# New home for the gathered expert inputs, and a new order for the vector engine's prologue to each layer's experts

A Trainium2 kernel in raw Bass, reviewed for correctness before it was run.

## The reference

~~~python
import jax, jax.numpy as jnp
from jax import lax
import numpy as np
D_MODEL = 1024
BATCH = 1
SEQ = 256
DEPTH = 2
DEC_BATCH = 8
DEC_SEQ = 4
PAST_LEN = 2048
PAGE_SIZE = 128
N_MIXERS = 2
N_CONV_LAYERS = (DEPTH + N_MIXERS - 1) // N_MIXERS
N_RET_LAYERS = DEPTH // N_MIXERS
CONV_DIM = D_MODEL
CONV_WIDTH = 3
RET_HEADS = 4
RET_DK = D_MODEL // RET_HEADS
RET_DV = 2 * RET_DK
RET_CHUNK = 128
ROPE_BASE = 10000.0
N_MEM = 256
XA_HEADS = 4
XA_DIM = D_MODEL // XA_HEADS
XA_WIDTH = XA_HEADS * XA_DIM
N_GROUPS = 4
EXPERTS_PER_GROUP = 8
N_EXPERTS = N_GROUPS * EXPERTS_PER_GROUP
TOP_K_IN_GROUP = 2
EXPERT_FF = 256
EPS = 1e-6
CONV_MIX_W = 3 * CONV_DIM
CONV_IN = CONV_MIX_W + XA_WIDTH
CONV_OUT_IN = CONV_DIM + XA_WIDTH
RET_MIX_W = 2 * RET_HEADS * RET_DK + 2 * RET_HEADS * RET_DV
RET_IN = RET_MIX_W + XA_WIDTH
RET_OUT_IN = RET_HEADS * RET_DV + XA_WIDTH
kernel_name = 'hybrid_conv_retention_hmoe_step'
def rmsnorm(x, g):
    xf = x.astype(jnp.float32)
    y = xf * lax.rsqrt(jnp.mean(xf * xf, axis=-1, keepdims=True) + EPS) * g.astype(jnp.float32)
    return y.astype(x.dtype)
def rotary(x, pos):
    half = x.shape[-1] // 2
    inv = ROPE_BASE ** (-jnp.arange(half, dtype=jnp.float32) / half)
    ang = pos.astype(jnp.float32)[:, None] * inv[None, :]
    cos = jnp.cos(ang)[None, :, None, :]
    sin = jnp.sin(ang)[None, :, None, :]
    x1, x2 = x[..., :half], x[..., half:]
    return jnp.concatenate([x1 * cos - x2 * sin, x1 * sin + x2 * cos], axis=-1)
def causal_conv(u, state, w):
    T = u.shape[1]
    full = jnp.concatenate([state.astype(u.dtype), u], axis=1)
    y = sum(w[k].astype(u.dtype) * full[:, k:k + T] for k in range(CONV_WIDTH))
    return y, full[:, T:]
def conv_mixer(z, state, w):
    b_gate = z[..., :CONV_DIM]
    c_gate = z[..., CONV_DIM:2 * CONV_DIM]
    v = z[..., 2 * CONV_DIM:3 * CONV_DIM]
    y, new_state = causal_conv(c_gate * v, state, w)
    return b_gate * y, new_state
def retention_scan(q, k, v, s0, log_g):
    B, T = q.shape[0], q.shape[1]
    L = RET_CHUNK if T % RET_CHUNK == 0 else T
    n = T // L
    idx = jnp.arange(L)
    diff = idx[:, None] - idx[None, :]
    decay = jnp.where(diff[None] >= 0,
                      jnp.exp(jnp.maximum(diff, 0)[None].astype(jnp.float32) * log_g[:, None, None]),
                      0.0)
    inner = jnp.exp((idx + 1).astype(jnp.float32)[:, None] * log_g[None, :])
    tail = jnp.exp((L - 1 - idx).astype(jnp.float32)[:, None] * log_g[None, :])
    full = jnp.exp(L * log_g)
    def to_chunks(a):
        return jnp.moveaxis(a.reshape((B, n, L) + a.shape[2:]), 1, 0)
    def step(s, qkv):
        qc, kc, vc = qkv
        scores = jnp.einsum('blhd,bmhd->bhlm', qc, kc) * decay[None]
        o_intra = jnp.einsum('bhlm,bmhe->blhe', scores, vc)
        o_cross = jnp.einsum('blhd,bhde->blhe', qc, s) * inner[None, :, :, None]
        s_new = full[None, :, None, None] * s + jnp.einsum(
            'blhd,blhe->bhde', kc * tail[None, :, :, None], vc)
        return s_new, o_intra + o_cross
    s_fin, o = lax.scan(step, s0, (to_chunks(q), to_chunks(k), to_chunks(v)))
    o = jnp.moveaxis(o, 0, 1).reshape(B, T, RET_HEADS, RET_DV)
    return o, s_fin
def retention_mixer(z, state, pos, gn_g):
    B, T = z.shape[0], z.shape[1]
    qd = RET_HEADS * RET_DK
    vd = RET_HEADS * RET_DV
    q = z[..., :qd].reshape(B, T, RET_HEADS, RET_DK).astype(jnp.float32)
    k = z[..., qd:2 * qd].reshape(B, T, RET_HEADS, RET_DK).astype(jnp.float32)
    v = z[..., 2 * qd:2 * qd + vd].reshape(B, T, RET_HEADS, RET_DV).astype(jnp.float32)
    g = z[..., 2 * qd + vd:2 * qd + 2 * vd].astype(jnp.float32)
    q = rotary(q, pos)
    k = rotary(k, pos) * (RET_DK ** -0.5)
    log_g = jnp.log1p(-jnp.exp2(-5.0 - jnp.arange(RET_HEADS, dtype=jnp.float32)))
    o, s_new = retention_scan(q, k, v, state.astype(jnp.float32), log_g)
    mu = jnp.mean(o, axis=-1, keepdims=True)
    var = jnp.mean(jnp.square(o - mu), axis=-1, keepdims=True)
    o = ((o - mu) * lax.rsqrt(var + EPS)).reshape(B, T, vd) * gn_g.astype(jnp.float32)
    return (jax.nn.silu(g) * o).astype(z.dtype), s_new
def cross_attn(q, mem_k, mem_v):
    B, T = q.shape[0], q.shape[1]
    s = jnp.einsum('bthd,bmhd->bhtm', q.astype(jnp.float32), mem_k.astype(jnp.float32)) * (XA_DIM ** -0.5)
    p = jax.nn.softmax(s, axis=-1)
    o = jnp.einsum('bhtm,bmhd->bthd', p, mem_v.astype(jnp.float32))
    return o.reshape(B, T, XA_WIDTH).astype(q.dtype)
def hier_moe(h, w_group, w_router, w_gate_up, w_down):
    def one_seq(hs):
        hf = hs.astype(jnp.float32)
        lg = hf @ w_group.astype(jnp.float32)
        pg = jax.nn.softmax(lg, axis=-1)
        g = jnp.argmax(lg, axis=-1)
        pg_sel = jnp.take_along_axis(pg, g[:, None], axis=1)[:, 0]
        le = (hf @ w_router.astype(jnp.float32)).reshape(-1, N_GROUPS, EXPERTS_PER_GROUP)
        sel = jnp.take_along_axis(le, g[:, None, None], axis=1)[:, 0]
        pe = jax.nn.softmax(sel, axis=-1)
        topv, topi = lax.top_k(pe, TOP_K_IN_GROUP)
        wts = topv / jnp.sum(topv, axis=-1, keepdims=True) * pg_sel[:, None]
        eidx = g[:, None] * EXPERTS_PER_GROUP + topi
        gate = jnp.sum(jax.nn.one_hot(eidx, N_EXPERTS, dtype=jnp.float32) * wts[..., None], axis=1)
        gu = jnp.einsum('td,edf->tef', hs, w_gate_up)
        act = jax.nn.silu(gu[..., :EXPERT_FF]) * gu[..., EXPERT_FF:] * gate[..., None].astype(hs.dtype)
        return jnp.einsum('tef,efd->td', act, w_down)
    return lax.map(one_seq, h)
def trunk(x, pos, conv_states, ret_states, mem_ks, mem_vs, norm_mix, norm_ffn, conv_w_in, conv_w,
          conv_w_out, ret_w_in, ret_gn, ret_w_out, moe_w_group, moe_w_router, moe_w_gate_up,
          moe_w_down, final_norm):
    B, T = x.shape[0], x.shape[1]
    new_conv, new_ret = [], []
    for i in range(DEPTH):
        h = rmsnorm(x, norm_mix[i])
        j = i // N_MIXERS
        if i % N_MIXERS == 0:
            z = h @ conv_w_in[j]
            mix, ns = conv_mixer(z[..., :CONV_MIX_W], conv_states[j], conv_w[j])
            new_conv.append(ns)
            q_x = z[..., CONV_MIX_W:]
            w_out = conv_w_out[j]
        else:
            z = h @ ret_w_in[j]
            mix, ns = retention_mixer(z[..., :RET_MIX_W], ret_states[j], pos, ret_gn[j])
            new_ret.append(ns)
            q_x = z[..., RET_MIX_W:]
            w_out = ret_w_out[j]
        xa = cross_attn(q_x.reshape(B, T, XA_HEADS, XA_DIM), mem_ks[i], mem_vs[i])
        x = x + jnp.concatenate([mix, xa], axis=-1) @ w_out
        x = x + hier_moe(rmsnorm(x, norm_ffn[i]), moe_w_group[i], moe_w_router[i],
                         moe_w_gate_up[i], moe_w_down[i])
    return rmsnorm(x, final_norm), jnp.stack(new_conv), jnp.stack(new_ret)
def setup_inputs(seed: int = 0) -> dict:
    key = jax.random.key(seed)
    ks = jax.random.split(key, 24)
    f32 = jnp.float32
    def nrm(k, shape, scale):
        return jax.random.normal(k, shape, f32) * scale
    return {
        'x_prompt': nrm(ks[0], (BATCH, SEQ, D_MODEL), 1.0),
        'x_sample': nrm(ks[1], (DEC_BATCH, DEC_SEQ, D_MODEL), 1.0),
        'state_conv': nrm(ks[2], (N_CONV_LAYERS, DEC_BATCH, CONV_WIDTH - 1, CONV_DIM), 1.0),
        'state_ret': nrm(ks[3], (N_RET_LAYERS, DEC_BATCH, RET_HEADS, RET_DK, RET_DV), 0.25),
        'cache_mem_k': nrm(ks[4], (DEPTH, DEC_BATCH, N_MEM, XA_HEADS, XA_DIM), 1.0),
        'cache_mem_v': nrm(ks[5], (DEPTH, DEC_BATCH, N_MEM, XA_HEADS, XA_DIM), 1.0),
        'mem_prompt': nrm(ks[6], (BATCH, N_MEM, D_MODEL), 1.0),
        'norm_mix': 1.0 + nrm(ks[7], (DEPTH, D_MODEL), 0.02),
        'norm_ffn': 1.0 + nrm(ks[8], (DEPTH, D_MODEL), 0.02),
        'mem_norm': 1.0 + nrm(ks[9], (DEPTH, D_MODEL), 0.02),
        'w_mem_kv': nrm(ks[10], (DEPTH, D_MODEL, 2 * XA_WIDTH), D_MODEL ** -0.5),
        'conv_w_in': nrm(ks[11], (N_CONV_LAYERS, D_MODEL, CONV_IN), D_MODEL ** -0.5),
        'conv_w': nrm(ks[12], (N_CONV_LAYERS, CONV_WIDTH, CONV_DIM), CONV_WIDTH ** -0.5),
        'conv_w_out': nrm(ks[13], (N_CONV_LAYERS, CONV_OUT_IN, D_MODEL), CONV_OUT_IN ** -0.5),
        'ret_w_in': nrm(ks[14], (N_RET_LAYERS, D_MODEL, RET_IN), D_MODEL ** -0.5),
        'ret_gn': 1.0 + nrm(ks[15], (N_RET_LAYERS, RET_HEADS * RET_DV), 0.02),
        'ret_w_out': nrm(ks[16], (N_RET_LAYERS, RET_OUT_IN, D_MODEL), RET_OUT_IN ** -0.5),
        'moe_w_group': nrm(ks[17], (DEPTH, D_MODEL, N_GROUPS), D_MODEL ** -0.5),
        'moe_w_router': nrm(ks[18], (DEPTH, D_MODEL, N_EXPERTS), D_MODEL ** -0.5),
        'moe_w_gate_up': nrm(ks[19], (DEPTH, N_EXPERTS, D_MODEL, 2 * EXPERT_FF), D_MODEL ** -0.5),
        'moe_w_down': nrm(ks[20], (DEPTH, N_EXPERTS, EXPERT_FF, D_MODEL), EXPERT_FF ** -0.5),
        'final_norm': 1.0 + nrm(ks[21], (D_MODEL,), 0.02),
    }
def reference(x_prompt, x_sample, state_conv, state_ret, cache_mem_k, cache_mem_v, mem_prompt,
              norm_mix, norm_ffn, mem_norm, w_mem_kv, conv_w_in, conv_w, conv_w_out, ret_w_in,
              ret_gn, ret_w_out, moe_w_group, moe_w_router, moe_w_gate_up, moe_w_down, final_norm):
    B = x_prompt.shape[0]
    mk, mv = [], []
    for i in range(DEPTH):
        kv = rmsnorm(mem_prompt, mem_norm[i]) @ w_mem_kv[i]
        mk.append(kv[..., :XA_WIDTH].reshape(B, N_MEM, XA_HEADS, XA_DIM))
        mv.append(kv[..., XA_WIDTH:].reshape(B, N_MEM, XA_HEADS, XA_DIM))
    mem_k_prompt = jnp.stack(mk)
    mem_v_prompt = jnp.stack(mv)
    pos_prompt = jnp.arange(SEQ, dtype=jnp.int32)
    pos_sample = PAST_LEN + jnp.arange(DEC_SEQ, dtype=jnp.int32)
    conv0 = [jnp.zeros((B, CONV_WIDTH - 1, CONV_DIM), x_prompt.dtype) for _ in range(N_CONV_LAYERS)]
    ret0 = [jnp.zeros((B, RET_HEADS, RET_DK, RET_DV), jnp.float32) for _ in range(N_RET_LAYERS)]
    y_prompt, conv_prompt, ret_prompt = trunk(
        x_prompt, pos_prompt, conv0, ret0,
        [mem_k_prompt[i] for i in range(DEPTH)], [mem_v_prompt[i] for i in range(DEPTH)],
        norm_mix, norm_ffn, conv_w_in, conv_w, conv_w_out, ret_w_in, ret_gn, ret_w_out,
        moe_w_group, moe_w_router, moe_w_gate_up, moe_w_down, final_norm)
    y_sample, conv_sample, ret_sample = trunk(
        x_sample, pos_sample,
        [state_conv[j] for j in range(N_CONV_LAYERS)], [state_ret[j] for j in range(N_RET_LAYERS)],
        [cache_mem_k[i] for i in range(DEPTH)], [cache_mem_v[i] for i in range(DEPTH)],
        norm_mix, norm_ffn, conv_w_in, conv_w, conv_w_out, ret_w_in, ret_gn, ret_w_out,
        moe_w_group, moe_w_router, moe_w_gate_up, moe_w_down, final_norm)
    return (y_prompt, y_sample, conv_prompt, conv_sample, ret_prompt, ret_sample, mem_k_prompt, mem_v_prompt)
_drawn_inputs = setup_inputs
def setup_inputs(seed=0):
    import zlib
    import numpy as np
    out = dict(_drawn_inputs(seed))
    spreads = {}
    factors = {'mem_norm': 2.768, 'ret_gn': 3.099, 'final_norm': 2.752}
    for name, (base, spread) in spreads.items():
        noise = np.random.default_rng([zlib.crc32(name.encode()), seed]).standard_normal(out[name].shape)
        drawn = base * np.exp(spread * noise) if base else spread * noise
        out[name] = __import__('jax').numpy.asarray(drawn.astype(out[name].dtype))
    for name, factor in factors.items():
        out[name] = (out[name] * factor).astype(out[name].dtype)
    return out
~~~

## The kernel before

This version passed the check below.

Parts that the change does not touch are left out, as marked.

~~~python
from contextlib import ExitStack
import numpy as np
import concourse.bass as bass
from concourse import mybir
F32 = mybir.dt.float32
I32 = mybir.dt.int32
U32 = mybir.dt.uint32
ALU = mybir.AluOpType
ACT = mybir.ActivationFunctionType
AX = mybir.AxisListType
P = 128
D = 1024
KD = D // P
TP, NB, NS = 256, 8, 4
TD = NB * NS
T = TP + TD
PAST = 2048
NM = 256
H = 4
DV = 512
FF = 256
NE, NG = 32, 4
EPG = NE // NG
EPS = 1e-6
SLOT = 4096
R = 7
SPILL = 6
FILL = 1
CAP = 32
PASSES = -(-T // CAP)
PK = 4
PACKS = NE // PK
SPILL_PE = {"picked": 1, "gate_up": 2, "gates_turned": 3, "act_turned": 4, "rows": 5}
SPILL_DVE = {"began": 1, "selected": 2, "gated": 3, "xt_out": 7, "gates_out": 8, "silu": 9, "act": 10,
             "actT_out": 11, "rows_out": 13, "added": 21}
STEP_PE, STEP_DVE = 13, 20
FIRST = ((0, 2), (2, 4), (4, 8))
PIECE = (0, 0, 1, 1, 2, 2, 2, 2)
BIG = 3.0e38
BLK = [(0, 128), (128, 128), (256, 32)]
LOGG = [float(np.log1p(-np.exp2(-5.0 - h))) for h in range(H)]
SEQ_A = ([("kv0", c) for c in range(4)] + [("cin", c) for c in range(8)] + [("kc0", c) for c in range(4)]
         + [("vc0", c) for c in range(4)] + [("cout", c) for c in range(4)])
MEMORY_IN = {1: 1, 3: 2, 5: 3}
# ... lines 45 to 54 left out
HOLD = 3
RIN_BLOCKS = (2, 3, 5, 6, 8, 9, 11, 12)
SEQ_B = ([("rin", 0)]
# ... lines 58 to 60 left out
SEQ = SEQ_A + pack_sequence(0) + SEQ_B + pack_sequence(1)
EXTRA = {("gu", (0, 1, 1)): 0, ("gu", (0, 1, 2)): 4, ("gu", (1, 1, 1)): 1, ("gu", (1, 1, 2)): 2, ("gu", (1, 1, 3)): 3,
# ... lines 63 to 65 left out
LOADED_AHEAD_OF = {("gu", (0, 1, 0)): (("gu", (0, 1, 1)), ("gu", (0, 0, 3))), ("gu", (0, 1, 3)): (("gu", (0, 1, 2)),),
# ... lines 67 to 70 left out
HELD_BEFORE = {("dn", (1, 2, 1)): ("gu", (1, 1, 1)), ("gu", (1, 3, 0)): ("gu", (1, 1, 2)),
               ("dn", (0, 2, 1)): ("gu", (0, 1, 1)), ("dn", (0, 2, 0)): ("gu", (0, 1, 2))}
SPLIT = ("gu", (1, 2, 0))
RING = [name for name in SEQ if name not in EXTRA]
for held in range(HOLD + 1):
    RING.insert(RING.index(("rin", 0)) + 1 + R * held, ("held", held))
AT = {name: n for n, name in enumerate(RING)}
LOADS = {name: sum(1 for m in range(n % R, n + 1, R) if RING[m][0] != "held") for n, name in enumerate(RING)}
SPILL_AT = {("dn", (l, PACKS - 1, 1)): l for l in range(2)}
# ... lines 80 to 96 left out
CC, NCC = constant_columns()
PC, NPC = parameter_columns()
def build(nc, a):
    with ExitStack() as ctx:
        def sb(name, words, dt=F32):
            return ctx.enter_context(nc.sbuf_tensor(name, [P, words], dt))
        sems = {}
        def S(name):
            if name not in sems:
                sems[name] = ctx.enter_context(nc.semaphore(name))
            return sems[name]
        ring = sb("ring", R * SLOT)
        cst = sb("cst", NCC)
        par = sb("par", NPC)
# ... lines 111 to 114 left out
        bank = [ctx.enter_context(nc.psum_tensor(f"bank{i}", [P, 512], F32)) for i in range(8)]
# ... lines 116 to 125 left out
        def v4(ap, o, k):
            return ap.rearrange("p (o k n) -> p o k n", o=o, k=k)
        HM1, KTO, VO, SQO, CATO, PHO, QMO = 0, 2048, 4096, 6144, 8448, 15360, 18688
        xT, hT = v3(xT_[:, :], KD), v3(hT_[:, :], KD)
        hm1 = v3(ar(HM1, KD * NM), KD)
        KT = v3(ar(KTO, 2048), 8)
        V = v3(ar(VO, 2048), 2)
        sq = v3(ar(SQO, KD * T), KD)
        cat = v3(ar(CATO, 24 * T), 24)
        memT = v3(ar(CATO, KD * NM), KD)
        hm0 = v3(ar(CATO + 2048, KD * NM), KD)
        hmu = v3(ar(CATO + 4096, KD * NM), KD)
        qx = v3(ar(PHO, 8 * T), 8)
        qm_ = ar(QMO, 8 * T)
        qm = v3(qm_, 8)
        qm_diag = qm.rearrange("p h (b x) -> p h b x", x=TD + NS)[:, :, :, 0:NS]
        half_t = T // 2
        quarter = SLOT // 4
        sums = [v4(ar(o, quarter), 2, 4) for o in (QMO, QMO + quarter, CATO + 8 * T)]
        mixed = [v3(ar(CATO + 16 * T + 2 * T * i, 2 * T), 4) for i in range(4)]
        z = v3(ar(CATO + 8 * T + quarter, 4 * T), 4)
        kept = v3(ar(PHO + 2752, T), 2)
        u_sb = v3(ar(PHO + 2752 + T, T), 2)
        held = AT[("held", 0)] % R * SLOT
        turned_ = [v3(ring[:, held + 2 * T * i:held + 2 * T * i + 2 * T], 4) for i in range(4)]
        first_w = [v3(ring[:, held + 8 * T + 512 * o:held + 8 * T + 512 * o + 512], 4) for o in range(2)]
        second_w = [v3(ring[:, held + 8 * T + 1024:held + 8 * T + 1536], 4), v3(ar(SQO + 1760, 512), 4)]
        zr = v3(ar(PHO, 4 * T), 4)
        kept_r, u_r, rot2 = v3(ar(PHO + 4 * T, T), 2), v3(ar(PHO + 5 * T, T), 2), ar(PHO + 6 * T, T)
        full = [ar(SQO + 576 + 306 * i, 306) for i in range(2)]
        yc = [ar(SQO + 1188 + 288 * i, T) for i in range(2)]
        stc = v3(ar(PHO + 2304, 128), 8)
        cvp = v3(ar(PHO + 2432, 16), 8)
        cvs = v3(ar(PHO + 2448, 128), 8)
        Pm = [hT_[:, 256 * i:256 * i + 256] for i in range(2)]
        PT = [v3(hT_[:, 512 + 512 * i:1024 + 512 * i], 2) for i in range(2)]
        od = hT_[:, 1536:1792]
        mx, nb_, rs, rr = (small[:, 9 * i:9 * i + 9] for i in range(4))
        qTh, kTh = v3(ar(PHO, 576), 2), v3(ar(PHO + 576, 576), 2)
        vtok = v3(ar(PHO + 2304, 1024), 2)
        s1, on = v3(ar(HM1, 1024), 2), v3(ar(HM1 + 1024, 1024), 2)
        ktail, ST = v3(ar(SQO, 512), 2), ar(SQO + 512, 384)
        rot = ar(SQO + 896, 288)
        dec = CATO + 16 * T
        early = v3(ar(CATO + 2048, KD * T), KD)
        cosr, sinr = ar(SQO + 1184, T), ar(SQO + 1472, T)
        vdec, odec, ocr = ar(dec, 512), ar(dec + 512, 512), ar(dec + 1024, 512)
        kvar = [ar(dec + 1536 + 256 * i, 256) for i in range(2)]
        STd = ar(dec + 2048, TD)
        th = [ar(SQO + 1184 + 288 * i, T) for i in range(2)]
        bn6, mv, gv = small[:, 36:48], small[:, 48:52], small[:, 52:56]
        idle = small[0:1, 62:63]
        nrm = ar(PHO + 2752, 576)
        ms, rstd = nrm[:, 0:288], nrm[:, 288:576]
        ro = [PHO]
        def rt(n, dt=F32):
            x = ar(ro[0], n)
            ro[0] += n
            return x if dt == F32 else x.bitcast(dt)
        rlx = v3(bank[0][:, 0:120], 3)
        rlg, rle = rlx[:, :, 0:NG], rlx[:, :, NG:NG + NE]
        em8, e8 = (v3(rt(24), 3) for _ in range(2))
        ei8 = v3(rt(24, U32), 3)
        g4, lg4 = v3(rt(12), 3), v3(rt(12), 3)
        gmax, gf, ng, ne, gs, es, fr = (rt(3) for _ in range(7))
        pen = v3(rt(12), 3)
        lem = rt(96).rearrange("p (b g e) -> p b g e", b=3, g=NG)
        ef, pe2, idxf = (v3(rt(6), 3) for _ in range(3))
        oh = rt(192).rearrange("p (b k e) -> p b k e", b=3, k=2)
        prod = rt(192).rearrange("p (b k e) -> p b k e", b=3, k=2)
        M, Gm = v3(rt(96), 3), v3(rt(96), 3)
        cmx, cgt, npf = rt(1), rt(PASSES - 1), rt(1)
        rk = v3(rt(3 * NE), 3)
        router = rt(576)
        wr_sb, lpart = router[:, 0:288], router[:, 288:576]
        ms3, rstd3 = rt(3), rt(3)
        npass = small[:, 60:62].bitcast(I32)
        ROUTE = 1728
        assert ro[0] <= PHO + ROUTE and PHO + ROUTE + 3072 <= 20992
        XGO = CATO + 2048 + SLOT
        htok_ = v3(ar(PHO + ROUTE, 2048), 2)
        htok = [htok_[:, b, :] for b in range(2)]
        htok3 = ar(PHO + ROUTE + 2048, 256)
        yo = ar(CATO, 1024)
        onehot = ar(SQO, 3 * P).rearrange("p (b c s) -> p b c s", b=3, c=PK)
        gated = ar(SQO + 384, 3 * P).rearrange("p (b c s) -> p b c s", b=3, c=PK)
        onehot_m, gated_m = v3(ar(SQO, 3 * P), 3), v3(ar(SQO + 384, 3 * P), 3)
        act_, tg = ar(SQO + 768, FF), ar(SQO + 1024, FF)
        actT = v3(ar(SQO + 1280, FF), 2)
        GT = ar(SQO + (KD - 1) * T, T)
        xgT = v3(ar(XGO, 1024), KD)
        xgT_x = v3(ar(HM1, 1024), KD)
        def picked_bank(m):
            return v3(bank[X_BANKS[m]][:, 0:256], 2)
        def slot(s):
            return ring[:, s * SLOT:(s + 1) * SLOT]
        def landed(eng, name):
            n = AT[name]
            eng.wait_ge(S(f"landed{n % R}"), 16 * LOADS[name])
            return slot(n % R)
        def beside(name):
            half, waves = SLOT // 2, CC["cos"][0]
            return {0: (ar(CATO + 2048, half), ar(CATO + 4096, half)),
                    1: (ar(KTO, half), ar(VO, half)),
                    2: (ar(CATO + 2048, half), ar(CATO + 4096, half)),
                    3: (hT_[:, 0:half], ar(HM1, half)),
                    4: (hT_[:, 0:half], ar(VO, half)),
                    5: (ar(CATO, 1024), ar(SQO + 768, 1536), ar(QMO + 1472, 512), ar(KTO + 1024, 1024)),
                    6: (ar(CATO, 1024), ar(SQO + 768, 1536), router[:, 0:512], cst[:, waves:waves + 1024]),
                    8: (ar(KTO, SLOT),), 9: (ar(CATO + 2048, SLOT),), 10: (ar(CATO + 2048, SLOT),),
                    11: (hT_[:, 0:half], ar(VO, half))}[EXTRA[name]]
        def first_half():
            waves = CC["cos"][0]
            return ar(PHO + ROUTE + 2304, 1536), cst[:, waves + 1088:waves + 1600]
        def beside_in(name):
            home, loads = {0: ("cat_home", 2), 10: ("cat_home", 3), 2: ("cat_home", 5), 9: ("cat_home", 6),
                           1: ("memory_home", 2), 8: ("memory_home", 3), 4: ("h_home", 2), 11: ("h_home", 4), 3: ("h_home", 6),
                           5: ("mixed_home", 4), 6: ("mixed_home", 8)}[EXTRA[name]]
            return S(home), 16 * loads
        def blocks(parts, width=512):
            return [part[:, o:o + width] for part in parts for o in range(0, part.shape[1], width)]
        KV_BANKS = ((0, 1, 2, 3, 4, 5, 6, 7), (3, 4, 4, 3, 4, 3, 4, 3))
        def chain(eng, key, ins):
            counts[key] = counts.get(key, 0) + 1
            ins.then_inc(S(key), 1)
            eng.wait_ge(S(key), counts[key])
        def rin_banks(c):
            return [bank[b][:, 0:T] for b in ((0, 1, 2, 3), None, (0, 1, 0, 1))[c % 3]] if c < 13 else \
                [bank[b][:, 0:T] for b in (2, 3, 1, 0)]
        X_BANKS = (0, 1, 5, 6)
        SPREAD = ((2, 3, 4), (0, 1, 4))
        JOBS = (0, 1, None, 2, 3, 4, 5, 6, 7)
        DECODE = JOBS.index(None)
        GATE_ORDER = (2, 3, 0, 1)
        counts = {}
        block = ctx.enter_context(nc.Block())
        NORM = {"mem": 0, "mix0": 1, "ffn0": 2, "mix1": 3, "ffn1": 4, "final": 5}
        COLLECTED = {"mem": 0, "mix0": 1, "mix1": 3}
        SUMS = {"mem": 0, "mix0": 1, "mix1": 2, "final": 3}
        NORM_DONE = {"mem": 16, "mix0": 24, "mix1": 32, "final": 40}
        def wait_used(eng, name):
            k, c = name
            if k in ("gu", "dn"):
                l, i, part = c
                eng.wait_ge(S("gu_sum" if k == "gu" else "y_sum"), (4 if k == "gu" else 2) * (PACKS * l + i) + part + 1)
                return
            sem, v = {"kv0": ("kv_sum", 2 * (c + 1)), "kv1": ("kv_sum", 8 + 2 * (c + 1)),
                      "cin": ("cin_sum", 7 * c + 6), "rin": ("rin_sum", rin_count(c + 1, 0) if k == "rin" else 0),
                      "held": ("rin_sum", rin_count(RIN_BLOCKS[-1], 7)),
                      "kc0": ("dec_scores", c + 1), "kc1": ("dec_scores", 4 + c + 1),
                      "vc0": ("dec_pv", c + 1), "vc1": ("dec_pv", 4 + c + 1),
# ... lines 277 to 282 left out
        MIXING = {"c11": 1, "s4": 2, "u3": 3, "c22": 4, "s1": 5, "c21": 6, "s3": 7, "s2": 8, "c12": 9}
# ... lines 284 to 287 left out
        CIN_MIXED, CIN_KEPT = 3 + 9 * 7 + 6, 3 * 8
        OUT_CHUNKS = (4, 6)
        OUT_STEPS = ("s2", "x11", "y11", "w", "x2", "x1", "x21", "x12")
        BESIDE = {"y11": "t3", "x2": "t1", "x1": "t2", "x21": "t4"}
# ... lines 292 to 301 left out
        OUT_ORDER = [{key: n + 1 for n, key in enumerate(out_order(i))} for i in range(2)]
        RIN_FIRST = CIN_MIXED + len(OUT_ORDER[0])
        OUT_FIRST = (CIN_MIXED, RIN_FIRST + 4 + 5 * len(RIN_BLOCKS))
# ... lines 305 to 312 left out
        OUT_PRODUCT = {"p7": 1, "p1": 2, "p2": 3, "p6": 4, "p5": 5, "p4": 6, "p3": 7}
# ... lines 314 to 319 left out
        def out_turned(i, b):
            at = ((CATO + 16 * T, KTO), (SQO, PHO + ROUTE, CATO))[i][b]
            return [v3(ar(at + 2 * T * n, 2 * T), 4) for n in range(4)]
        def out_banks():
            return [v3(bank[b][:, 0:T], 2) for b in (3, 2, 1, 4)]
        LAST_BANKS = (1, 4, 2, 3)
        TOKEN_TILE = 0
# ... lines 327 to 350 left out
        def _(sp):
            sp.dma_start(par[:, :], a["par"]).then_inc(S("par_in"), 16)
            half = SLOT // 2
            for q, (k0, k1) in enumerate(FIRST):
                sp.dma_start(memT[:, k0:k1, :], a["memT"][:, k0:k1, :]).then_inc(S(f"mem_in{q}"), 16)
# ... lines 356 to 423 left out
            for name in RING:
# ... lines 425 to 436 left out
                if n == 0:
                    sp.dma_start(slot(0)[:, half:SLOT], src[:, half:SLOT]).then_inc(S("landed0"), 16)
                elif name == SPLIT:
                    sp.dma_start(slot(n % R)[:, half:SLOT], src[:, half:SLOT]).then_inc(S(f"landed{n % R}"), 16)
                elif name == RING[-1]:
                    sp.dma_start(slot(n % R)[:, 0:half], src[:, 0:half]).then_inc(S("last_half"), 16)
                    sp.dma_start(slot(n % R)[:, half:SLOT], src[:, half:SLOT]).then_inc(S(f"landed{n % R}"), 16)
                else:
                    sp.dma_start(slot(n % R)[:, 0:src.shape[1]], src).then_inc(S(f"landed{n % R}"), 16)
# ... lines 446 to 454 left out
        def _(pe):
# ... lines 456 to 462 left out
            def memory_kv(i, j, part=range(2)):
# ... lines 464 to 469 left out
                if c < 2:
                    w = v3(wc[:, mb * (SLOT // 2):(mb + 1) * (SLOT // 2)], KD)
                    if i == 0 and j == 0:
                        for k in range(KD):
# ... lines 474 to 632 left out
            SCALED_AFTER = {(0, 3): 0, (0, 6): 1, (1, 3): 2, (1, 6): 3, (2, 3): 4, (2, 7): 5, (3, 4): 6}
# ... lines 634 to 663 left out
            def partial_sums(i):
                E = NG + NE
# ... lines 666 to 720 left out
            def gate_up_landed(L, i, c):
# ... lines 722 to 725 left out
                if name == SPLIT:
                    pe.wait_ge(S("half_home"), 32)
                    return blocks(first_half() + (landed(pe, name)[:, SLOT // 2:SLOT],))
                return blocks((landed(pe, name),))
            def down_landed(L, i, n):
# ... lines 731 to 1122 left out
            QUAD_AFTER = {(0, 7): 0, (1, 3): 1, (1, 7): 2}
# ... lines 1124 to 1154 left out
        def _(act):
# ... lines 1156 to 1274 left out
            def experts(L):
                def picked_out(i):
                    for m in (0, 2):
                        act.wait_ge(S("x_picked"), 4 * PACKS * L + 4 * i + m + 1)
                        act.activation(xgT[:, 2 * m:2 * m + 2, :], picked_bank(m), ACT.Copy) \
                           .then_inc(S("xt_out_a"), 1)
                picked_out(0)
                for i in range(PACKS):
                    if i == PACKS - 1:
# ... lines 1284 to 1287 left out
                    if i + 1 < PACKS:
                        picked_out(i + 1)
                    if L == 0 and i == 0:
                        memory_ahead(1)
# ... lines 1292 to 1402 left out
        def _(dve):
# ... lines 1404 to 1522 left out
                    dve.wait_ge(S("mixing"), out_mixed(i, "x11", c))
                    dve.tensor_tensor(upper[:, :, 0:half_t], upper[:, :, 0:half_t], side, ALU.add) \
                       .then_inc(S("mixing"), 1)
                    if turns_next(i, c):
                        turn_tokens(i, c // 2 + 1, (BESIDE["y11"],))
                    dve.wait_ge(S("kept"), out_kept(i, c))
                    dve.tensor_tensor(out_u[i], out_u[i], third, ALU.add).then_inc(S("mixing"), 1)
                    dve.wait_ge(S("mixing"), out_mixed(i, "w", c))
                    dve.tensor_tensor(both, both, out_u[i].unsqueeze(2).to_broadcast([P, 2, 2, half_t]), ALU.add) \
                       .then_inc(S("mixing"), 1)
                    if turns_next(i, c):
                        turn_tokens(i, c // 2 + 1, (BESIDE["x2"],))
                    dve.wait_ge(S("proj"), projected(i, c, OUT_PRODUCT["p5"]))
                    dve.wait_ge(S("mixing"), out_mixed(i, "x2", c))
                    dve.tensor_tensor(late, late, fifth.unsqueeze(1).to_broadcast([P, 2, 2, half_t]), ALU.add) \
                       .then_inc(S("mixing"), 1)
                    if turns_next(i, c):
                        turn_tokens(i, c // 2 + 1, (BESIDE["x1"],))
                    dve.wait_ge(S("proj"), projected(i, c, OUT_PRODUCT["p4"]))
                    dve.wait_ge(S("mixing"), out_mixed(i, "x1", c))
                    dve.tensor_tensor(lower[:, :, 0:half_t], lower[:, :, 0:half_t], side, ALU.add) \
                       .then_inc(S("mixing"), 1)
                    if turns_next(i, c):
                        turn_tokens(i, c // 2 + 1, (BESIDE["x21"],))
                    if c == OUT_CHUNKS[i] - 2:
                        scale(i, 0)
                        scale(i, 1)
                    dve.wait_ge(S("proj"), projected(i, c, OUT_PRODUCT["p3"]))
                    dve.tensor_tensor(upper[:, :, half_t:T], upper[:, :, half_t:T], top, ALU.add) \
                       .then_inc(S("mixing"), 1)
                scale(i, 2)
                scale(i, 3)
                for o in range(4, KD):
                    dve.wait_ge(S("proj"), projected(i, OUT_CHUNKS[i] - 1, o - 3))
                    dve.tensor_tensor(xT[:, o, :], xT[:, o, :], bank[LAST_BANKS[o - 4]][:, 0:T], ALU.add) \
                       .then_inc(S("mixing"), 1)
                    scale(i, o)
                    for k in {4: (1,), 5: (2, 3), 6: (4, 5, 6), 7: ()}[o]:
                        add_square(f"ffn{i}", T, k)
            def route(i):
                dve.wait_ge(S("logits"), i + 1)
                V_(dve.tensor_reduce(gmax, rlg, AX.X, ALU.max))
                V_(dve.tensor_tensor(pen, rlg, gmax.unsqueeze(2).to_broadcast([P, 3, NG]), ALU.is_equal))
                V_(dve.scalar_tensor_tensor(out=pen, in0=C("slots")[:, 0:NG].unsqueeze(1).to_broadcast([P, 3, NG]),
                                            scalar=-float(NE + 1), in1=pen, op0=ALU.add, op1=ALU.mult))
                V_(dve.tensor_reduce(gf, pen, AX.X, ALU.min))
                V_(dve.tensor_tensor(pen, pen, gf.unsqueeze(2).to_broadcast([P, 3, NG]), ALU.not_equal))
                V_(dve.scalar_tensor_tensor(out=lem, in0=pen.unsqueeze(3).to_broadcast([P, 3, NG, EPG]), scalar=-BIG,
                                            in1=rle.rearrange("p b (g e) -> p b g e", g=NG),
                                            op0=ALU.mult, op1=ALU.add))
                lemf = lem.rearrange("p b g e -> p b (g e)")
                for b in range(3):
                    dve.max(em8[:, b, :], lemf[:, b, :]).then_inc(S("top"), 1)
                for b in range(3):
                    dve.wait_ge(S("top"), 3 * i + b + 1)
                    ins = dve.max_index(ei8[:, b, :], em8[:, b, :], lemf[:, b, :])
                V_(ins)
                V_(dve.tensor_scalar(ef, ei8[:, :, 0:2], 1.0, None, ALU.add))
                V_(dve.tensor_tensor(oh, C("slots").unsqueeze(1).unsqueeze(1).to_broadcast([P, 3, 2, NE]),
                                     ef.unsqueeze(3).to_broadcast([P, 3, 2, NE]), ALU.is_equal))
                dve.tensor_tensor(M, oh[:, :, 0, :], oh[:, :, 1, :], ALU.add).then_inc(S("chosen"), 1)
                dve.tensor_copy(lg4[:, 0:2, :], rlg[:, 0:2, :])
                dve.tensor_copy(lg4[0:TD, 2, :], rlg[0:TD, 2, :]).then_inc(S("chosen"), 1)
                dve.wait_ge(S("chosen"), 2 * i + 1)
                dve.wait_ge(S("ranks"), i + 1)
                ranks = v3(bank[5][:, 0:4 * NE], 4)
                dve.scalar_tensor_tensor(out=rk[:, 0:2, :], in0=ranks[:, 0:2, :], scalar=1.0, in1=M[:, 0:2, :],
                                         op0=ALU.add, op1=ALU.mult)
                V_(dve.tensor_copy(M[:, 2, :], ranks[:, 3, :]))
                V_(dve.scalar_tensor_tensor(out=rk[:, 2, :], in0=ranks[:, 2, :], scalar=1.0, in1=M[:, 2, :],
                                            op0=ALU.add, op1=ALU.mult))
            def gates_known(i):
                dve.wait_ge(S("rstd_tok"), i + 1)
                dve.scalar_tensor_tensor(out=ng, in0=gmax, scalar=-1.0, in1=rstd3, op0=ALU.mult, op1=ALU.mult) \
                   .then_inc(S("gate_maxima"), 1)
                dve.scalar_tensor_tensor(out=ne, in0=em8[:, :, 0], scalar=-1.0, in1=rstd3, op0=ALU.mult, op1=ALU.mult) \
                   .then_inc(S("gate_maxima"), 1)
                dve.wait_ge(S("gate_exps"), 6 * i + 6)
                V_(dve.reciprocal(es, es))
                V_(dve.tensor_tensor(pe2, e8[:, :, 0:2], es.unsqueeze(2).to_broadcast([P, 3, 2]), ALU.mult))
                V_(dve.tensor_tensor(fr, pe2[:, :, 0], pe2[:, :, 1], ALU.add))
                V_(dve.tensor_tensor(fr, fr, gs, ALU.mult))
                V_(dve.reciprocal(fr, fr))
                V_(dve.tensor_scalar(fr, fr, 0.5, None, ALU.mult))
                V_(dve.tensor_tensor(pe2, pe2, fr.unsqueeze(2).to_broadcast([P, 3, 2]), ALU.mult))
                for k in range(2):
                    V_(dve.tensor_tensor(prod[:, :, k, :], oh[:, :, k, :],
                                         pe2[:, :, k].unsqueeze(2).to_broadcast([P, 3, NE]), ALU.mult))
                V_(dve.tensor_tensor(Gm, prod[:, :, 0, :], prod[:, :, 1, :], ALU.add))
            def passes_known(i):
                dve.wait_ge(S("counted"), i + 1)
                V_(dve.tensor_reduce(cmx[0:1, :], bank[4][0:1, 0:NE], AX.X, ALU.max))
                V_(dve.tensor_scalar(cgt[0:1, :], C("thr")[0:1, :], cmx[0:1, 0:1], None, ALU.is_lt))
                V_(dve.tensor_reduce(npf[0:1, :], cgt[0:1, :], AX.X, ALU.add))
                dve.tensor_copy(npass[0:1, i:i + 1], npf[0:1, :]).then_inc(S(f"npass{i}"), 1)
            def chosen_slots(e):
                return dve.tensor_tensor(onehot, C("slots").unsqueeze(1).unsqueeze(1).to_broadcast([P, 3, PK, CAP]),
                                         rk[:, :, bass.ds(e, PK)].unsqueeze(3).to_broadcast([P, 3, PK, CAP]),
                                         ALU.is_equal)
            def slot_gates(e):
                return dve.tensor_tensor(gated, onehot,
                                         Gm[:, :, bass.ds(e, PK)].unsqueeze(3).to_broadcast([P, 3, PK, CAP]), ALU.mult)
            def silu_up(done):
                done(dve.scalar_tensor_tensor(out=tg, in0=tg, scalar=1.0, in1=bank[2][:, 0:FF],
                                              op0=ALU.add, op1=ALU.mult))
                return dve.tensor_tensor(act_, tg, bank[2][:, FF:2 * FF], ALU.mult)
            def add_rows(o, b):
                return dve.tensor_tensor(xT[:, o, :], xT[:, o, :], bank[b][:, 0:T], ALU.add)
            def experts(L):
                def select(i):
                    chosen_slots(PK * i).then_inc(S("selected"), 1)
                def gates(i):
                    dve.wait_ge(S("selected"), PACKS * L + i + 1)
                    slot_gates(PK * i).then_inc(S("gated"), 1)
                def picked_out(i):
                    for m in (1, 3):
                        dve.wait_ge(S("x_picked"), 4 * PACKS * L + 4 * i + m + 1)
                        dve.tensor_copy(xgT[:, 2 * m:2 * m + 2, :], picked_bank(m)).then_inc(S("xt_out_d"), 1)
                def add_pack(i, part=range(KD)):
                    for o in part:
                        dve.wait_ge(S("spread"), KD * PACKS * L + KD * i + o + 1)
                        add_rows(o, SPREAD[i == PACKS - 2][o % 3]).then_inc(S("y_added"), 1)
                select(0)
                gates_known(L)
                gates(0)
                picked_out(0)
                dve.wait_ge(S("gated"), PACKS * L + 1)
                select(1)
                passes_known(L)
                for i in range(PACKS):
                    if i == PACKS - 1:
                        dve.wait_ge(S(f"npass{L}"), 1)
                        more = dve.value_load(npass[0:1, L:L + 1], min_val=0, max_val=PASSES - 1)
                    if i == PACKS - 1:
                        add_pack(i - 1)
                    dve.wait_ge(S("tanh"), PACKS * L + i + 1)
                    silu_up(lambda ins: V_(ins)).then_inc(S("act_ready"), 1)
                    if i + 1 < PACKS:
                        picked_out(i + 1)
                    dve.wait_ge(S("act_turned"), PACKS * L + i + 1)
                    dve.tensor_copy(actT, v3(bank[3][:, 0:FF], 2)).then_inc(S("actT_out"), 1)
                    if i and i < PACKS - 1:
                        add_pack(i - 1)
                    if i + 1 < PACKS:
                        dve.wait_ge(S("gt_turned"), PACKS * L + i + 1)
                        gates(i + 1)
                    if i + 2 < PACKS:
                        dve.wait_ge(S("gated"), PACKS * L + i + 2)
                        select(i + 2)
                    if i == PACKS - 1:
                        add_pack(i, range(4))
                    if i == PACKS - 1 and L == 1:
                        for k in range(1, 4):
                            dve.wait_ge(S("squared"), KD * NORM["final"] + k + 1)
                            ins = dve.tensor_tensor(hT[:, 0, :], hT[:, 0, :], hT[:, k, :], ALU.add)
                            if k < 3:
                                V_(ins)
                        ins.then_inc(S("squares_added"), 1)
                    dve.wait_ge(S("y_sum"), 2 * PACKS * L + 2 * i + 2)
                    if i == PACKS - 1 and L == 1:
                        dve.tensor_copy(yo[:, 512:768], bank[6][:, 0:256]).then_inc(S("y_out_d"), 1)
                    else:
                        dve.tensor_copy(yo[:, 512:1024], bank[6][:, :]).then_inc(S("y_out_d"), 1)
                add_pack(PACKS - 1, range(4, KD))
                with dve.If(more > 0):
                    dve.wait_ge(S("y_added"), KD * PACKS * L + KD * PACKS)
                    dve.memset(cmx[0:1, :], 0.0).then_inc(S(f"spill_dve{L}"), 1)
                    with dve.Fori(0, more) as p:
                        dve.tensor_scalar(rk, rk, -float(CAP), None, ALU.add).then_inc(S(f"spill_shift{L}"), 1)
                        with dve.Fori(0, PACKS) as i:
                            it = p * PACKS + i
                            dve.wait_ge(S(f"spill_shift{L}"), p + 1)
                            chosen_slots(i * PK).then_inc(S(f"spill_dve{L}"), 1)
                            dve.wait_ge(S(f"spill_dve{L}"), it * STEP_DVE + SPILL_DVE["selected"])
                            slot_gates(i * PK).then_inc(S(f"spill_dve{L}"), 1)
                            dve.wait_ge(S(f"spill_pe{L}"), it * STEP_PE + SPILL_PE["picked"])
                            for m in range(4):
                                dve.tensor_copy(xgT_x[:, 2 * m:2 * m + 2, :], picked_bank(m)) \
                                   .then_inc(S(f"spill_dve{L}"), 1)
                            dve.wait_ge(S(f"spill_pe{L}"), it * STEP_PE + SPILL_PE["gates_turned"])
                            dve.tensor_copy(GT, bank[7][:, 0:T]).then_inc(S(f"spill_dve{L}"), 1)
                            dve.wait_ge(S(f"spill_tanh{L}"), it + 1)
                            def settled(ins):
                                ins.then_inc(S(f"spill_dve{L}"), 1)
                                dve.wait_ge(S(f"spill_dve{L}"), it * STEP_DVE + SPILL_DVE["silu"])
                            silu_up(settled).then_inc(S(f"spill_dve{L}"), 1)
                            dve.wait_ge(S(f"spill_pe{L}"), it * STEP_PE + SPILL_PE["act_turned"])
                            dve.tensor_copy(actT, v3(bank[3][:, 0:FF], 2)).then_inc(S(f"spill_dve{L}"), 1)
                            dve.wait_ge(S(f"spill_pe{L}"), it * STEP_PE + SPILL_PE["rows"])
                            for n in range(2):
                                dve.tensor_copy(yo[:, n * 512:(n + 1) * 512], bank[5 + n][:, :]) \
                                   .then_inc(S(f"spill_dve{L}"), 1)
                            for o in range(KD):
                                dve.wait_ge(S(f"spill_pe{L}"), it * STEP_PE + (SPILL_PE["rows"] + o + 1))
                                add_rows(o, SPREAD[0][o % 3]).then_inc(S(f"spill_dve{L}"), 1)
                    dve.wait_ge(S(f"spill_dve{L}"), more * (STEP_DVE * PACKS) + 1)
                    dve.memset(cmx[0:1, :], 0.0).then_inc(S(f"spilled{L}"), 1)
# ... lines 1720 to 2074 left out
OUTS = {"out_y": (P, KD, T), "out_cvp": (P, 8, 2), "out_cvs": (P, 8, 16), "out_rp": (H, P, 2, DV),
        "out_rs": (2 * H, P, SLOT), "out_mk": (2, P, KD, NM), "out_mv": (2, NM, D)}
def feature_major(v, k):
    return np.ascontiguousarray(v.reshape(-1, k, P).transpose(2, 1, 0))
# ... lines 2079 to 2082 left out
def out_blocks(w, blocks):
    w = w.reshape(blocks, 2, 4, P, 2, 2, 2, P)
    out = np.ascontiguousarray(w.transpose(0, 4, 3, 5, 1, 6, 2, 7)[:, :, :, ::-1]).reshape(2 * blocks, P, SLOT)
    out[-1] = w[-1, :, :, :, 1].transpose(2, 3, 4, 0, 1, 5).reshape(P, SLOT)
    return out
def constants():
# ... lines 2089 to 2097 left out
    pos = np.concatenate([np.arange(TP), np.tile(PAST + np.arange(NS), NB)]).astype(f)
# ... lines 2099 to 2123 left out
def lay_out(x):
# ... lines 2125 to 2132 left out
    w = x["w_mem_kv"].reshape(2, KD, P, 4, 2, 256)
    o["wkv"] = np.ascontiguousarray(np.concatenate([w[:, :, :, :2].transpose(0, 3, 2, 4, 1, 5).reshape(2, 2, P, SLOT),
                                                    w[:, :, :, 2:].transpose(0, 3, 2, 1, 4, 5).reshape(2, 2, P, SLOT)],
                                                   1).reshape(8, P, SLOT))
    w = x["conv_w_in"][0].reshape(D, 4, 8, P)
    w = tiles(w.transpose(0, 2, 1, 3)[:, :, [1, 2, 0, 3]].reshape(D, -1), KD, 4).reshape(8, P, 2, 2, 2, 4, P)
    o["cin"] = np.ascontiguousarray(w.transpose(0, 1, 2, 4, 3, 5, 6).reshape(8, P, SLOT))
    o["cout"] = out_blocks(x["conv_w_out"][0], 2)
    w = x["ret_w_in"][0]
# ... lines 2142 to 2146 left out
    for c in RIN_BLOCKS:
        o["rin"][c] = o["rin"][c].reshape(P, 2, 2, 2, 4, P).transpose(0, 1, 3, 2, 4, 5).reshape(P, SLOT)
    for h in range(H):
        o["rin"][3 * h + 1] = heads[4 * h + 2].reshape(KD, P, DV).transpose(1, 0, 2).reshape(P, SLOT)
    o["rout"] = out_blocks(x["ret_w_out"][0], 3)
    o["kc"] = np.ascontiguousarray(x["cache_mem_k"].reshape(2, 4, 2, NM, 8, P).transpose(0, 1, 5, 2, 4, 3)
                                   .reshape(8, P, SLOT))
    o["vc"] = np.ascontiguousarray(x["cache_mem_v"].reshape(2, 4, 2, 2, P, D).transpose(0, 1, 4, 2, 3, 5)
                                   .reshape(8, P, SLOT))
    o["st"] = np.ascontiguousarray(x["state_ret"][0].reshape(2, 4, H, 2, P, DV).transpose(2, 0, 4, 1, 3, 5)
                                   .reshape(2 * H, P, SLOT))
    o["stc"] = np.ascontiguousarray(x["state_conv"][0].reshape(NB, 2, 8, P).transpose(3, 2, 0, 1).reshape(P, 8, 16))
    w = np.concatenate([x["moe_w_group"], x["moe_w_router"]], 2)
    o["wr"] = np.ascontiguousarray(w.reshape(2, KD, P, NG + NE).transpose(0, 2, 1, 3).reshape(2, P, KD * 36))
    o["gu"] = np.ascontiguousarray(x["moe_w_gate_up"].reshape(2, PACKS, PK, 4, 2, P, 2 * FF)
                                   .transpose(0, 1, 3, 5, 2, 4, 6).reshape(2 * NE, P, SLOT))
    w = np.ascontiguousarray(x["moe_w_down"].reshape(2, PACKS, PK, 2, P, 2, 512)
                             .transpose(0, 1, 5, 4, 2, 3, 6)).reshape(2, PACKS, 2, P, SLOT)
    w[:, :, 1] = w[:, :, 1].reshape(2, PACKS, P, 2 * PK, 2, 256).transpose(0, 1, 2, 4, 3, 5).reshape(2, PACKS, P, SLOT)
    o["dn"] = w.reshape(4 * PACKS, P, SLOT)
    return o
def unpack(r):
# ... lines 2169 to 2177 left out
def kernel(**inputs):
# ... lines 2179 to 2183 left out
    a = {n: nc.dram_tensor("in_" + n, v.shape, mybir.dt.from_np(v.dtype), kind="ExternalInput").ap()
         for n, v in arrays.items()}
    for n, shape in OUTS.items():
        a[n] = nc.dram_tensor(n, shape, F32, kind="ExternalOutput").ap()
# ... lines 2188 to 2191 left out
~~~

## The change

The vector engine currently computes all the gate weights before it copies its half of the first pack's gathered tokens out of PSUM, so the first gate and up products wait for arithmetic they do not use. The change splits `gates_known`. The negated maxima go out first so that the scalar engine can start its exponentials, then the first pack is copied out, and the rest of the gate arithmetic follows. To allow that order, `xgT` moves from a place that overlapped the router's scratch to the 1024 words just after `yo`.

~~~diff
--- before.py
+++ after.py
@@ -201,9 +201,9 @@
         ms3, rstd3 = rt(3), rt(3)
         npass = small[:, 60:62].bitcast(I32)
         ROUTE = 1728
         assert ro[0] <= PHO + ROUTE and PHO + ROUTE + 3072 <= 20992
-        XGO = CATO + 2048 + SLOT
+        XGO = CATO + 1024
         htok_ = v3(ar(PHO + ROUTE, 2048), 2)
         htok = [htok_[:, b, :] for b in range(2)]
         htok3 = ar(PHO + ROUTE + 2048, 256)
         yo = ar(CATO, 1024)
@@ -1590,14 +1590,15 @@
                                          op0=ALU.add, op1=ALU.mult)
                 V_(dve.tensor_copy(M[:, 2, :], ranks[:, 3, :]))
                 V_(dve.scalar_tensor_tensor(out=rk[:, 2, :], in0=ranks[:, 2, :], scalar=1.0, in1=M[:, 2, :],
                                             op0=ALU.add, op1=ALU.mult))
-            def gates_known(i):
+            def maxima_known(i):
                 dve.wait_ge(S("rstd_tok"), i + 1)
                 dve.scalar_tensor_tensor(out=ng, in0=gmax, scalar=-1.0, in1=rstd3, op0=ALU.mult, op1=ALU.mult) \
                    .then_inc(S("gate_maxima"), 1)
                 dve.scalar_tensor_tensor(out=ne, in0=em8[:, :, 0], scalar=-1.0, in1=rstd3, op0=ALU.mult, op1=ALU.mult) \
                    .then_inc(S("gate_maxima"), 1)
+            def gates_known(i):
                 dve.wait_ge(S("gate_exps"), 6 * i + 6)
                 V_(dve.reciprocal(es, es))
                 V_(dve.tensor_tensor(pe2, e8[:, :, 0:2], es.unsqueeze(2).to_broadcast([P, 3, 2]), ALU.mult))
                 V_(dve.tensor_tensor(fr, pe2[:, :, 0], pe2[:, :, 1], ALU.add))
@@ -1642,11 +1643,12 @@
                     for o in part:
                         dve.wait_ge(S("spread"), KD * PACKS * L + KD * i + o + 1)
                         add_rows(o, SPREAD[i == PACKS - 2][o % 3]).then_inc(S("y_added"), 1)
                 select(0)
+                maxima_known(L)
+                picked_out(0)
                 gates_known(L)
                 gates(0)
-                picked_out(0)
                 dve.wait_ge(S("gated"), PACKS * L + 1)
                 select(1)
                 passes_known(L)
                 for i in range(PACKS):
~~~

## The check

The check is the build for the chip, then a run in the instruction-level simulator with its race detector on. The run must end, and the outputs must be finite and agree with the reference within bounds. The ways it can end:

A. it passes
B. a data race: two accesses to the same memory (SBUF, PSUM or DRAM) that nothing orders, a PSUM bank conflict among them
C. a semaphore race: a wait that different increments can meet, or an increment or clear that is not ordered with a wait and can change what the wait sees
D. deadlock or hang: instructions wait on each other for ever, whether the build finds the cycle, the simulator stops, or the run times out
E. NaN or inf turns up in an output or on the way
F. wrong values: finite, but they differ from the reference by more than the check allows
G. a read of memory that was never written or still holds another tile's data, or an access out of bounds
H. the build refuses the kernel: no space, an operand or instruction that the hardware rules do not allow, or a check of the builder such as low-precision accumulation
I. the chip stops the program with an error

## The review, before the run

**Why the old order was needed.** `CATO` is 8448, so the old `XGO = CATO + 2048 + SLOT` is 14592 and `xgT` ran to 15616. `PHO` is 15360, so chunks 6 and 7 (copy m = 3, on the vector engine) lay over `PHO`..`PHO+256`. Counting the `rt` calls, those words are `em8`, `e8`, `ei8`, `g4`, `lg4`, the seven 3-word vectors, `pen`, `lem`, `ef`, `pe2`, `idxf` and the first 13 words of `oh`. `gates_known` still reads several of these, so reordering without the move would destroy them. The new range is 9472..10496 and is clear of them.

**Neighbours of the new range, CATO+1024..CATO+2048.**
- `yo = ar(CATO, 1024)` ends where it begins.
- Homes 0, 2, 9 and 10 of `beside` begin at CATO+2048, where it ends. Homes 5 and 6 take only `ar(CATO, 1024)`.
- `early`, `sums[2]`, `z`, `mixed` and `dec` all start at CATO+2048 or later.
- `memT` is dead once `cat` is written over it. The spill loop gathers into `xgT_x` at `HM1`.

**Earlier users of the range.** In layer 0 these are `cat` rows 3 to 7. In layer 1 they are also the `out_turned(1, 2)` tiles, at CATO..CATO+2304. The tensor engine reads these in the output projection, which precedes the picks in its own stream. Both writers of `xgT` wait for `x_picked`, so those reads are over. The old place had the same protection: it overlapped `out_turned(0, 0)` in layer 0 and `cat` rows 21 to 23 in layer 1.

**Later users.** Layer 1's `cat` rows depend on projections issued after layer 0's last gate and up product, so they cannot overtake its read of `xgT`.

**Reuse of `onehot`.** `select(1)` overwrites what pick 0 reads. `picked_out(0)` waits for `x_picked` up to 4·PACKS·L + 4 and still comes before `select(1)`. `gates(0)` also reads `onehot`, and the wait on `gated` before `select(1)` is kept.

**What `xt_out_d` no longer implies.** Its first two increments used to follow `gates(0)`; now they do not. The first pack's gate and up product reads `xgT` and weights, neither of which depends on gates. Turning the gates needs its own signal, `gated`, which still follows `slot_gates`. The read of bank 4 in `passes_known` came after `picked_out(0)` before and still does, so no bank 4 ordering is lost.

**Deadlock.** The vector engine now waits for `x_picked` before it waits for `gate_exps`. The scalar engine's exponentials need `gate_maxima`, and `maxima_known(L)` runs before `picked_out(0)`, so either scalar order works. Pick 0 reads `onehot`, whose `selected` is issued first, and the token rows. It would close a cycle only if the tensor engine waited for `gated` before pick 0. For later packs `picked_out(i + 1)` already comes before `gates(i + 1)`, and `SPILL_PE` puts "picked" before "gates_turned", so that is unlikely.

**Counts.** There are still 2 `gate_maxima` increments per layer, 2 `xt_out_d` and 1 `gated` for pack 0, and 1 `npass` per layer. The `V_` chain counts in trace order, so moving calls keeps it consistent.

**PSUM.** The vector engine copies from banks 1 and 6, the scalar engine from 0 and 5. The group logits in bank 0 were saved to `lg4`, the expert logits read into `lem`, and the ranks in bank 5 used, before `select(0)`.

**Numerics and shapes.** Operands, shapes and arithmetic are the same. All 1024 words of `xgT` are still written, 256 per copy.

**Least trust.** Code that is not shown could name CATO+1024 directly. Homes 5 and 6 skip those words while using odd fragments elsewhere, as if something once lived there. For home 5, its piece at `QMO + 1472` is exactly `PHO + ROUTE + 3072`, the bound in the assert. That exceeds today's 2304 words of token rows, so an older layout explains the gaps well enough.

Chances: A 0.81, B 0.07, C 0.01, D 0.05, E 0.01, F 0.02, G 0.02, H 0.01, I 0.00.
Forecast: A.

## The result

The version passed the check. It also gave the right result on a Trainium2 chip.

## An earlier try

An earlier version of this change failed with a data race:

~~~text
RaceCondition: Single-core race (core 0)
READ(arena) without proper synchronization with prior op WRITE(arena) which is DVE instruction #353, but this READ is only synchronized with DVE instructions through #352.
Prior Instruction I-7584 : DVE TensorCopy wait:S[x_picked]>=4 out=[dt.float32@arena_set+15360:[[20992, 128], [1, 256]]] in=[dt.float32@bank6_set:[[512, 128], [1, 256]]]  update:S[xt_out_d]++1
Current Instruction I-7586 : DVE Reciprocal wait:S[gate_exps]>=6 out=[dt.float32@arena_set+15471:[[20992, 128], [1, 3]]] in=[dt.float32@arena_set+15471:[[20992, 128], [1, 3]]]  update:S[vector_chain]++1
~~~

From that version to this one:

~~~diff
--- before.py
+++ after.py
@@ -196,19 +196,19 @@
         M, Gm = v3(rt(96), 3), v3(rt(96), 3)
         cmx, cgt, npf = rt(1), rt(PASSES - 1), rt(1)
         rk = v3(rt(3 * NE), 3)
         router = rt(576)
         wr_sb, lpart = router[:, 0:288], router[:, 288:576]
         ms3, rstd3 = rt(3), rt(3)
         npass = small[:, 60:62].bitcast(I32)
         ROUTE = 1728
         assert ro[0] <= PHO + ROUTE and PHO + ROUTE + 3072 <= 20992
-        XGO = CATO + 2048 + SLOT
+        XGO = CATO + 1024
         htok_ = v3(ar(PHO + ROUTE, 2048), 2)
         htok = [htok_[:, b, :] for b in range(2)]
         htok3 = ar(PHO + ROUTE + 2048, 256)
         yo = ar(CATO, 1024)
         onehot = ar(SQO, 3 * P).rearrange("p (b c s) -> p b c s", b=3, c=PK)
         gated = ar(SQO + 384, 3 * P).rearrange("p (b c s) -> p b c s", b=3, c=PK)
         onehot_m, gated_m = v3(ar(SQO, 3 * P), 3), v3(ar(SQO + 384, 3 * P), 3)
         act_, tg = ar(SQO + 768, FF), ar(SQO + 1024, FF)
         actT = v3(ar(SQO + 1280, FF), 2)
~~~

## Which parts matter

Each of these was run through the same check:

- the change without its part at lines 205 to 205 (from `XGO = CATO + 2048 + SLOT`) of the kernel before: failed with a data race ("RaceCondition: Single-core race (core 0) / READ(arena) without proper synchronization with prior op WRITE(arena) which is DVE instruction #353, but this READ is only synchronized with DVE instructions through #352. / Prior Instruction I-7584 : DVE TensorCopy wait:S[x_picked]>=4 out=[dt.float32@arena_set+15360:[[20992, 128], [1, 256]]] in=[dt.float32@bank6_set:[[512, 128], [1, 256]]]  update:S[xt_out_d]++1")

## Why

The explanation rests on one address range, and the runs decide it.

**Why the move is needed.** The old `XGO = CATO + 2048 + SLOT` is 8448 + 2048 + 4096 = 14592. The copy for m = 3 writes `xgT[:, 6:8, :]`, which starts at 14592 + 6·128 = 15360 and covers 256 words. That start is also `PHO`, where the `rt` scratch begins.

Counting the `rt` calls puts `es` at offset 111: `em8`, `e8` and `ei8` take 72 words, `g4` and `lg4` 24, and `gmax`, `gf`, `ng`, `ne`, `gs` 15. That is word 15471, the address in the tool's `Reciprocal`.

The race pair can be placed by its waits. `x_picked` >= 4 is 4·PACKS·L + 4·i + m + 1 with L = 0, i = 0, m = 3. `gate_exps` >= 6 is `6 * i + 6` for layer 0. So the copy of pack 0 in layer 0 meets `V_(dve.reciprocal(es, es))`.

In the version before the change, `gates_known(L)` came ahead of `picked_out(0)`, so the overlap was harmless. The gate arithmetic had finished with those words before the copy arrived, and the values needed later, such as `rk` and `Gm`, live outside the 256 words. The reorder ended that.

**What the runs show.** The earlier try had the new order and the old address, and it failed with this race. The run of the change without its address part failed with the same report, which is printed there only as far as the prior instruction. The full version passed. So the reorder as written does not pass with the old address.

A wait between the copy and the reciprocal would have answered the reported pair, but the first 13 words of `oh` would still have been overwritten with gathered tokens before `gates_known` read them, and `es`, `e8` and `gs` would still share words with `xgT` (not run).

**Why the new range holds.** `XGO = CATO + 1024` gives 9472..10496. `yo = ar(CATO, 1024)` ends at 9472. Homes 0, 2, 9 and 10 in `beside` start at CATO+2048 = 10496. A start one word lower would overlap `yo`; one word higher would overlap those homes (not run).

**Why the new order holds.** `maxima_known(L)` comes right after `select(0)` on the vector engine, and its two instructions that increment `gate_maxima` are issued before that engine waits for `x_picked`. The wait on `gate_exps` stays inside `gates_known`, after the copies. Every semaphore still receives the same number of increments per layer.

`select(1)` overwrites `onehot`, which pick 0 and `gates(0)` both read. `picked_out(0)` waits until pick 0 has finished, and the wait on `gated` precedes `select(1)`. Placing `select(1)` ahead of `picked_out(0)` would let it write `onehot` while pick 0 may still read it (not run).

**Not settled.** No run shows the move without the reorder, nor whether the new order is faster. Nothing printed shows whether the check's data made `more > 0`, so the spill loop may not have run. The tensor engine's handling of `xgT` and of the gate turn lies in lines left out above; for those, the pass is the evidence.

## On a chip

The chip question is answered for this input: the version also gave the right result on a Trainium2 chip. The Trainium skill's VectorE page says that consecutive vector instructions with no semaphore between them can read stale data on trn2, so program order alone does not settle what the unsynchronised read in the earlier try would return. Neither the pass nor the chip run printed above shows the time saved by the new order.

## The review in hindsight

The forecast of a pass was right. The step that decided it was the first one: the review turned `XGO = CATO + 2048 + SLOT` into 14592..15616, saw that "chunks 6 and 7 (copy m = 3, on the vector engine) lay over `PHO`..`PHO+256`", and listed `rt` values that `gates_known` still reads. That is the overlap the race detector reported in the earlier try, down to the m = 3 copy; `es` is among the listed "seven 3-word vectors". It then checked the new range against both neighbours with numbers and checked the lost meaning of `xt_out_d`, whose first two increments moved ahead of `gates(0)`.

One place stayed an argument by likeness: that the tensor engine does not wait for `gated` before pick 0 was judged "unlikely" from later packs and `SPILL_PE`. The lines that would settle it are left out above, and the 5% kept on deadlock was a fair price. The doubt about something else living at CATO+1024 came to nothing in the run.

## What to carry to other kernels

When work on one engine is moved ahead of other work, work out the word ranges that the moved instructions read and write, and compare them with everything that the overtaken instructions, and the other engines working beside them, read or write. Two buffers may share words only because the old order kept their lifetimes apart, and nothing in the allocation lines says so. Here the reorder passed with the new address, and the run with the new order and the old address failed with a race. Check the new home at both ends, in words, against each buffer that is live there.
